# A change to a kernel

A Trainium2 kernel in raw Bass. Each change is traced through the code before it is run; then its result is given, and at the end why.

## The inputs

From the reference program:

~~~python
D_MODEL = 1024
BATCH = 1
SEQ = 1024
DEPTH = 2
N_MIXERS = 2
EXPAND = 2
D_INNER = EXPAND * D_MODEL
CONF_KERNEL = 31
HEADDIM = 64
SSD_HEADS = D_INNER // HEADDIM
SSD_GROUPS = 4
D_STATE = 128
SSD_CONV = 5
CHUNK = 128
SSD_CONV_DIM = D_INNER + 2 * SSD_GROUPS * D_STATE
SSD_IN = D_INNER + SSD_CONV_DIM + 2 * SSD_HEADS
N_CONF_LAYERS = (DEPTH + 1) // 2
N_SSD_LAYERS = DEPTH // 2
EPS = 1e-5
kernel_name = "bidir_conformer_ssd_hybrid"
_drawn_inputs = setup_inputs
def setup_inputs(seed: int = 0) -> dict:
    key = jax.random.key(seed)
    ks = jax.random.split(key, 20)
    f32 = jnp.float32
    NC, NS = N_CONF_LAYERS, N_SSD_LAYERS
    x = jax.random.normal(ks[0], (BATCH, SEQ, D_MODEL), f32)
    norm_w = 1.0 + 0.02 * jax.random.normal(ks[1], (DEPTH, D_MODEL), f32)
    final_norm_w = 1.0 + 0.02 * jax.random.normal(ks[2], (D_MODEL,), f32)
    cm_w_in = jax.random.normal(ks[3], (NC, D_MODEL, 3 * D_INNER), f32) * D_MODEL ** -0.5
    cm_dw_w = jax.random.normal(ks[4], (NC, CONF_KERNEL, D_INNER), f32) * CONF_KERNEL ** -0.5
    cm_dw_b = 0.02 * jax.random.normal(ks[5], (NC, D_INNER), f32)
    cm_ln_w = 1.0 + 0.02 * jax.random.normal(ks[6], (NC, D_INNER), f32)
    cm_ln_b = 0.02 * jax.random.normal(ks[7], (NC, D_INNER), f32)
    cm_w_out = jax.random.normal(ks[8], (NC, D_INNER, D_MODEL), f32) * D_INNER ** -0.5
    ssd_w_in = jax.random.normal(ks[9], (NS, D_MODEL, SSD_IN), f32) * D_MODEL ** -0.5
    ssd_conv_w = jax.random.normal(ks[10], (NS, SSD_CONV, SSD_CONV_DIM), f32) * SSD_CONV ** -0.5
    ssd_conv_b = 0.02 * jax.random.normal(ks[11], (NS, SSD_CONV_DIM), f32)
    u = jax.random.uniform(ks[12], (NS, 2, SSD_HEADS), f32)
    dt0 = jnp.exp(u * (math.log(0.1) - math.log(0.001)) + math.log(0.001))
    ssd_dt_bias = dt0 + jnp.log(-jnp.expm1(-dt0))
    ssd_A_log = jnp.log(jax.random.uniform(ks[13], (NS, 2, SSD_HEADS), f32, 1.0, 16.0))
    ssd_D = 1.0 + 0.1 * jax.random.normal(ks[14], (NS, SSD_HEADS), f32)
    ssd_norm_w = 1.0 + 0.02 * jax.random.normal(ks[15], (NS, D_INNER), f32)
    ssd_w_out = jax.random.normal(ks[16], (NS, D_INNER, D_MODEL), f32) * D_INNER ** -0.5
    return {"x": x, "norm_w": norm_w, "final_norm_w": final_norm_w,
            "cm_w_in": cm_w_in, "cm_dw_w": cm_dw_w, "cm_dw_b": cm_dw_b,
            "cm_ln_w": cm_ln_w, "cm_ln_b": cm_ln_b, "cm_w_out": cm_w_out,
            "ssd_w_in": ssd_w_in, "ssd_conv_w": ssd_conv_w, "ssd_conv_b": ssd_conv_b,
            "ssd_dt_bias": ssd_dt_bias, "ssd_A_log": ssd_A_log, "ssd_D": ssd_D,
            "ssd_norm_w": ssd_norm_w, "ssd_w_out": ssd_w_out}
def setup_inputs(seed=0):
    import zlib
    import numpy as np
    out = dict(_drawn_inputs(seed))
    spreads = {}
    factors = {'final_norm_w': 2.783,
     'cm_dw_b': 3.303,
     'cm_ln_w': 5.369,
     'cm_ln_b': 6.457,
     'ssd_conv_b': 2.683,
     'ssd_norm_w': 3.952}
    for name, (base, spread) in spreads.items():
        noise = np.random.default_rng([zlib.crc32(name.encode()), seed]).standard_normal(out[name].shape)
        drawn = base * np.exp(spread * noise) if base else spread * noise
        out[name] = __import__('jax').numpy.asarray(drawn.astype(out[name].dtype))
    for name, factor in factors.items():
        out[name] = (out[name] * factor).astype(out[name].dtype)
    return out
~~~

## The kernel

This version passes the check below. Parts that the changes do not touch are left out, as marked.

~~~python
from contextlib import ExitStack
import concourse.bass as bass
from concourse import mybir
F = mybir.dt.float32
R = mybir.dt.float32r
ALU = mybir.AluOpType
ACT = mybir.ActivationFunctionType
P = 128
D = 1024
S = 1024
E = 2048
KD = D // P
KE = E // P
T = S // P
TAPS = 31
PAD = (TAPS - 1) // 2
CTAPS = 5
CPAD = (CTAPS - 1) // 2
H = 32
HD = 64
G = 4
# ... lines 22 to 31 stand in the diff
N_OUT1 = 3 * KE
N_DT = N_OUT1 + KE
N_XBC = N_DT + 1
N_Z = N_XBC + NXBC
N_OUT2 = N_Z + KE
N_END = N_OUT2 + KE
V_DWB, V_LNW, V_LNB, V_CB, V_SNW = 0, KE, 2 * KE, 3 * KE, 3 * KE + NXBC
NV = V_SNW + KE
C_NAMES = ["ident", "upto", "from_", "ones", "mean", "neg_f", "neg_b", "pick"]
def loop(engine, n, body):
    body(0)
    with engine.Fori(1, n) as i:
        body(i)
def later(i):
    return not isinstance(i, int) or i > 0
def program(nc, wst, x, cvec, dww, cw, rows, srow, cst, out):
    with ExitStack() as ctx:
        def sb(name, shape, dt=F):
            return ctx.enter_context(nc.sbuf_tensor(name, shape, dt))
        def sem(name):
            return ctx.enter_context(nc.semaphore(name))
        def dram(name, shape):
            return nc.dram_tensor(name, shape, F, kind="Internal").ap()
        z1_d = dram("z1_d", [KE, P, S])
        h_d = dram("h_d", [T, P, D])
        xs_d = dram("xs_d", [T, P, E])
        bc_d = dram("bc_d", [T, P, 3, G, P])
        z2_d = dram("z2_d", [T, P, E])
# ... lines 60 to 66 stand in the diff
        pickR = sb("pickR", [P, 2 * H], R)
        c_f = {n: sb("c_" + n, [P, P if n != "pick" else 2 * H]) for n in C_NAMES}
        vec = sb("vec", [P, NV])
        taps = sb("taps", [P, KE * TAPS])
        ctaps = sb("ctaps", [P, NXBC * CTAPS])
        hrow = sb("hrow", [P, 5 * H])
        tap4 = sb("tap4", [P, 4 * TAPS])
        stat = sb("stat", [P, 64])
# ... lines 75 to 83 stand in the diff
        used = [0]
        def at(off, *shape):
            n = 1
            for s in shape:
                n *= s
            assert off + n <= AR, (off, shape)
            v = arena[:, off:off + n]
            names = "abcd"[:len(shape)]
            if len(shape) > 1:
                v = v.rearrange(f"p ({' '.join(names)}) -> p {' '.join(names)}",
                                **dict(zip(names, shape)))
            return v
# ... lines 96 to 98 left out
        r_junk = at(5 * D, D)
        cv = at(0, KE, S)
        o = KE * S
# ... lines 102 to 107 stand in the diff
        zst = at(o + 2 * S, 2, S)
        csum = at(o + 4 * S, S)
        rstd = csum
        cpad = at(0, 2, CP)
        csil = at(2 * CP, 2, S)
        stg = at(2 * CP + 2 * S, 2, T, P)
        z2b = at(2 * CP + 4 * S, T, HALF)
        dtt = at(2 * CP + 8 * S, 6, HALF)
        a2 = at(2 * CP + 8 * S + 6 * HALF, T, 2, 2 * H)
# ... lines 117 to 147 left out
        ps = ctx.enter_context(nc.psum_tensor("ps", [P, 8, HALF], F))
        c_ld = sem("c_ld")
# ... lines 150 to 159 left out
        r_hi = [sem(f"r{l}_hi") for l in range(2)]
        r_lo = [sem(f"r{l}_lo") for l in range(2)]
        a_fill, a_evac, a_um, a_tap, a_conv, a_cv, a_csum = (
# ... lines 163 to 168 stand in the diff
            sem(n) for n in ("l_mean", "l_xc", "l_sq", "l_var", "l_std", "l_rstd"))
        n_mul, n_silu, n_y = sem("n_mul"), sem("n_silu"), sem("n_y")
        n_zs = sem("n_zs")
# ... lines 172 to 194 left out
        s_ya, s_tb, s_ad, s_xD, s_dd, s_g = (sem(n) for n in ("s_ya", "s_tb", "s_ad", "s_xD", "s_dd", "s_g"))
        s_xf, s_stt, s_sd, s_S, s_tr, s_te = (sem(n) for n in ("s_xf", "s_stt", "s_sd", "s_S", "s_tr", "s_te"))
# ... lines 197 to 202 left out
        mm = nc.tensor.matmul
# ... lines 204 to 212 left out
        def _(sp):
            def wload(n, i=0, per=0):
                if not isinstance(i, int) or n + per * i >= 2:
                    sp.wait_ge(w_lo, n + per * i - 1)
                if isinstance(i, int):
                    src = wst[n + per * i]
                else:
                    src = wst[bass.ds(n + per * i, 1)].rearrange("a p w -> (a p) w")
                sp.dma_start(wraw[:, n % 2], src).then_inc(w_raw[n % 2], 16)
            def norm_loads(l, src):
                for t in range(T):
# ... lines 224 to 226 left out
                    if l == 0 and t == 1:
                        wload(0)
                        wload(1)
            norm_loads(0, x)
            def z_store(i, b, fills):
# ... lines 232 to 260 stand in the diff
                for t in range(T):
                    sp.wait_ge(o_h[0], T * h + t + 1)
                    sp.dma_start(h_d[t, :, HALF * h:HALF * (h + 1)], xres[:, t]).then_inc(h_st[h], 16)
                sp.wait_ge(h_st[h], 16 * T)
                if h == 0:
                    sp.dma_start(xres[:], x.rearrange("t p d -> p t d")[:, :, HALF:D]).then_inc(xr_ld[1], 16)
                    for n in range(N_OUT1 + 12, N_DT + 3):
                        wload(n)
            norm_loads(1, h_d)
            wload(N_DT + 3)
            def stores(n, b, what):
                sp.wait_ge(b_te, 4 * n + 2 * b + 2)
                dst = xs_d.rearrange("t p e -> p t e")[:, :, bass.ds((2 * n + b) * P, P)]
# ... lines 274 to 345 left out
        def _(act):
# ... lines 347 to 359 left out
            def split(n, i=0, per=0, free=None):
                act.wait_ge(w_raw[n % 2], 16 * (n // 2 + (per // 2) * i + 1))
                if free is not None:
                    act.wait_ge(*free)
                nc.scalar.copy(wh[:, n % 2], wraw[:, n % 2]).then_inc(w_hi, 1)
# ... lines 365 to 382 left out
            def conv_out(p):
                for b in range(2):
                    for h in range(2):
                        i = 2 * p + b
                        act.wait_ge(a_conv, 4 * p + 2 * b + h + 1)
                        dst = arena[:, bass.ds(i * S + HALF * h, HALF)]
                        nc.scalar.activation(dst, ps[:, 4 + 2 * b + h], ACT.Identity,
                                             bias=vec[:, bass.ds(V_DWB + i, 1)]).then_inc(a_cv, 1)
            def evac(m, i, per, kind, tile):
                n = m + per * i
                for h in range(2):
                    act.wait_ge(a_fill, 2 * n + h + 1)
                    src = ps[:, (2 * m + h) % 4]
                    if kind != "z" and later(tile):
                        act.wait_ge(a_um, 2 * tile - 1 + h)
                    if kind == "g":
                        nc.scalar.activation(sigb[:, h], src, ACT.Sigmoid).then_inc(a_evac, 1)
                    elif kind == "v":
                        nc.scalar.copy(vb[:, h], src).then_inc(a_evac, 1)
                    else:
                        zi, b = tile
                        if later(zi):
                            act.wait_ge(z_st[b], 16 * zi)
                        nc.scalar.copy(zst[:, b, HALF * h:HALF * (h + 1)], src).then_inc(a_evac, 1)
            def block_step(m, i, per, kind, tile):
# ... lines 408 to 439 stand in the diff
            def y_hi(l, m, src, scale):
                if m >= YR:
                    act.wait_ge(*tile_done(l, m - YR))
                if scale is None:
                    nc.scalar.copy(xTh[:, m % YR], src).then_inc(o_hi[l], 1)
                else:
                    nc.scalar.activation(y2h[:, m % YR].rearrange("p (t s) -> p t s", t=T), src, ACT.Copy,
# ... lines 447 to 452 stand in the diff
                if m < KE:
# ... lines 454 to 459 stand in the diff
            act.wait_ge(o_lo[0], 2 * KE)
            act.dma_start(r_w[:], rows[1:2, :].to_broadcast([P, D])).then_inc(rw_ld[1], 16)
# ... lines 462 to 467 left out
            def evac_sil(j, b, n2):
                for h in range(2):
                    act.wait_ge(b_fill, 4 * j + 2 * b + h + 1)
                    if h == 0 and later(j):
# ... lines 472 to 475 left out
            def sil(j, b):
                act.wait_ge(b_tap, CTAPS * (2 * j + b + 1))
                nc.scalar.activation(csil[:, b], ps[:, 2 + 2 * b:4 + 2 * b].rearrange("p a s -> p (a s)"),
                                     ACT.Silu).then_inc(b_sil, 1)
# ... lines 480 to 554 left out
            def chunk(c2):
                for b in range(2):
# ... lines 557 to 561 left out
                    for u in range(16):
# ... lines 563 to 566 left out
                        for e in range(4):
                            col = d * H + 4 * hq + e
                            last = nc.scalar.activation(Lb[:, u % 4, e], ps[:, 3 + u % 2, P * e:P * (e + 1)],
# ... lines 570 to 591 left out
        def _(pool):
            tt = nc.gpsimd.tensor_tensor
            def split(n, i=0, per=0):
                pool.wait_ge(w_hi, n + per * i + 1)
                tt(wl[:, n % 2], wraw[:, n % 2], wh[:, n % 2].bitcast(F), ALU.subtract).then_inc(w_lo, 1)
            nc.gpsimd.memset(stat[:, 63:64], -0.5).then_inc(cr2, 1)
            nc.gpsimd.memset(csum, 0.0).then_inc(cr2, 1)
            nc.gpsimd.memset(upad, 0.0).then_inc(a_pad, 1)
            def norm(l):
                for t in range(T):
                    pool.wait_ge(r_ss[l], t + 1)
                    nc.gpsimd.tensor_scalar(stat[:, 16 + t:17 + t], stat[:, t:t + 1], 1.0 / D, EPS,
                                            ALU.mult, ALU.add).then_inc(r_rs[l], 1)
# ... lines 605 to 607 left out
                    tt(stat[:, 32 + t:33 + t], stat[:, 16 + t:17 + t], stat[:, 63:64], ALU.pow).then_inc(r_rs[l], 1)
            norm(0)
            split(0)
            split(1)
            pool.wait_ge(a_pad, 1)
            def add_tile(i):
                pool.wait_ge(a_cv, 2 * i + 2)
                pool.wait_ge(a_csum, i) if later(i) else pool.wait_ge(cr2, 2)
                tt(csum, csum, arena[:, bass.ds(i * S, S)], ALU.add).then_inc(a_csum, 1)
            def make_u(i, slot, evacs):
                if later(i - 3):
                    pool.wait_ge(a_conv, 2 * i - 6)
                for h in range(2):
# ... lines 621 to 654 stand in the diff
                m -= YR - 1
                if m >= 0 and m % 2 == 1:
                    split(N_OUT1 + m // 2 + 2)
# ... lines 658 to 660 left out
            def xside(j):
                for b in range(2):
                    split(N_XBC + 1 + b, j, 2)
            loop(pool, KE // 2, xside)
# ... lines 665 to 669 left out
            for r, c in enumerate(range(T - 1, 0, -1)):
# ... lines 671 to 676 left out
                tt(xb_s.rearrange("p (h e) -> p h e", h=H), xs_s[:, b].rearrange("p (h e) -> p h e", h=H),
                   bcast(coef_s[:, c, H:2 * H], HD), ALU.mult).then_inc(p_xb, 1)
# ... lines 679 to 736 left out
            for t in range(T):
# ... lines 738 to 741 left out
                tt(stat[:, 32 + t:33 + t], stat[:, 16 + t:17 + t], stat[:, 63:64], ALU.pow).then_inc(f_rs, 1)
        @block.vector
        def _(dve):
            tt, ts, stt = nc.vector.tensor_tensor, nc.vector.tensor_scalar, nc.vector.scalar_tensor_tensor
            def norm(l):
                def lo(t):
                    for q in range(2):
                        dve.wait_ge(r_hi[l], 2 * t + q + 1)
                        cols = (slice(None), slice(4 * q, 4 * q + 4), slice(t * P, (t + 1) * P))
                        tt(xTl[cols], ps[:, 2 * (t % 2) + q].rearrange("p (k s) -> p k s", k=4),
                           xTh[cols].bitcast(F), ALU.subtract).then_inc(r_lo[l], 1)
                for t in range(T):
# ... lines 754 to 758 left out
                    stt(r_n[:, t % 2], r_x[:, t % 2], stat[:, 32 + t:33 + t], r_w, ALU.mult,
                        ALU.mult).then_inc(r_xn[l], 1)
# ... lines 761 to 764 left out
            def conv(q):
                dve.wait_ge(c_ld, 16 * (len(C_NAMES) + 4))
                if later(q):
                    dve.wait_ge(a_conv, 8 * q)
                nc.vector.tensor_copy(tap4[:], taps[:, bass.ds(q * 4 * TAPS, 4 * TAPS)]).then_inc(a_tap4, 1)
# ... lines 770 to 803 stand in the diff
            dve.wait_ge(l_rstd, 2)
            def mul(k):
                tt(cv[:, k], cv[:, k], rstd, ALU.mult).then_inc(n_mul, 1)
            def y_lo(l, m, src, scale):
                dve.wait_ge(o_hi[l], m + 1)
                if scale is None:
                    tt(xTl[:, m % YR], src, xTh[:, m % YR].bitcast(F), ALU.subtract).then_inc(o_lo[l], 1)
                else:
                    yh, yl = (v[:, m % YR].rearrange("p (t s) -> p t s", t=T) for v in (y2h, y2l))
                    stt(yl, src, scale, yh.bitcast(F), ALU.mult, ALU.subtract).then_inc(o_lo[l], 1)
            for k in range(LOOK + 1):
                mul(k)
            def residual(h):
                dve.wait_ge(xr_ld[h], 16)
                for t in range(T):
                    dve.wait_ge(o_t[0], T * h + t + 1)
                    tt(xres[:, t], ps[:, t], xres[:, t], ALU.add).then_inc(o_h[0], 1)
# ... lines 821 to 852 left out
            def taps5(j, b):
                i = 2 * j + b
                acc = ps[:, 2 + 2 * b:4 + 2 * b].rearrange("p a s -> p (a s)")
# ... lines 856 to 964 left out
            def residual2(h):
# ... lines 966 to 968 left out
                for t in range(T):
                    dve.wait_ge(o_t[1], T * h + t + 1)
                    cols = hf[:, t, HALF * h:HALF * (h + 1)]
# ... lines 972 to 985 left out
        def _(pe):
# ... lines 987 to 990 left out
            def norm(l):
                for t in range(T):
                    pe.wait_ge(r_xn[l], t + 1)
                    for q in range(2):
                        if t >= 2:
                            pe.wait_ge(r_lo[l], 2 * (t - 2) + q + 1)
                        for k in range(4):
                            last = nc.tensor.transpose(ps[:, 2 * (t % 2) + q, P * k:P * (k + 1)],
                                                       r_n[:, t % 2, P * (4 * q + k):P * (4 * q + k + 1)],
                                                       c_f["ident"][:])
                        last.then_inc(r_ps[l], 1)
            def by_channel(n, h, bank, sem_):
                cols = slice(HALF * h, HALF * (h + 1))
                for k in range(KD):
                    wc = slice(P * k, P * (k + 1))
                    last = mm3(ps[:, bank], wh[:, n % 2, wc], wl[:, n % 2, wc], xTh[:, k, cols], xTl[:, k, cols],
                               k == 0, k == KD - 1)
                last.then_inc(sem_, 1)
            pe.wait_ge(c_ld, 16 * (len(C_NAMES) + 4))
            norm(0)
            pe.wait_ge(r_lo[0], 2 * T)
            def conf_block(m, i=0, per=0):
                pe.wait_ge(w_lo, m + per * i + 1)
                for h in range(2):
                    f = 2 * m + h
# ... lines 1016 to 1039 stand in the diff
                        for kk in range(2):
                            m = KE * h + 2 * kp + kk
                            if kk == 0:
                                pe.wait_ge(w_lo, n0 + KE // 2 * h + kp + 1)
                            pe.wait_ge(o_lo[l], m + 1)
                            for t in range(T):
# ... lines 1046 to 1053 stand in the diff
                                yh, yl = ((xTh, xTl), (y2h, y2l))[l]
                                ys = 2 * parity(kp) + kk
                                last = mm3(ps[:, t], yh[:, ys, tc], yl[:, ys, tc], wh[:, s_, wc], wl[:, s_, wc],
                                           first and kk == 0, final and kk == 1)
                                if final and kk == 1:
                                    last.then_inc(o_t[l], 1)
                            if not (final and kk == 1):
                                last.then_inc(o_mm[l], 1)
                    par = [0]
                    def parity(kp):
                        return par[0]
                    par[0] = 0
                    pair(0, first=True)
                    with pe.Fori(0, KE // 4 - 1) as i:
                        par[0] = 1
                        pair(2 * i + 1)
                        par[0] = 0
# ... lines 1071 to 1077 stand in the diff
            s_ = N_DT % 2
            for t in range(T):
                for k in range(KD):
                    tc, wc = slice(P * t, P * (t + 1)), slice(2 * H * k, 2 * H * (k + 1))
                    last = mm3(ps[:, 7, 2 * H * t:2 * H * (t + 1)], xTh[:, k, tc], xTl[:, k, tc],
                               wh[:, s_, wc], wl[:, s_, wc], k == 0, k == KD - 1)
            last.then_inc(d_ps, 1)
            def fill(j, b):
                i = 2 * j + b
                pe.wait_ge(w_lo, N_XBC + i + 1)
                for h in range(2):
                    if later(j) or b:
                        pe.wait_ge(b_evac, 2 * i + h - 1)
                    by_channel(N_XBC + b, h, h, b_fill)
            def turn(done, b, sil_count, evac_count):
                pe.wait_ge(b_sil, sil_count)
                for h in range(2):
                    if evac_count is not None:
                        pe.wait_ge(b_te, evac_count + h)
                    for t in range(4):
                        last = nc.tensor.transpose(ps[:, 6 + h, P * t:P * (t + 1)],
                                                   csil[:, b, P * (4 * h + t):P * (4 * h + t + 1)], c_f["ident"][:])
                    last.then_inc(b_tr, 1)
# ... lines 1101 to 1117 left out
            for u in range(2):
# ... lines 1119 to 1122 left out
                for d, tri in enumerate(("upto", "from_")):
                    for c in range(4):
                        last = mm(ps[:, 4 + d, P * c:P * (c + 1)],
# ... lines 1126 to 1165 left out
            def chunk(c2):
                for b in range(2):
# ... lines 1168 to 1198 left out
                    def inside(hq):
# ... lines 1200 to 1211 left out
                        if hq % 2:
                            pe.wait_ge(s_xD, 4 * c + g + 1)
                            last = mm(ps[:, 5 + g % 2], c_f["ident"][:], xD[:, g % 2], start=False, stop=True,
# ... lines 1215 to 1230 left out
                    for g in range(G):
                        last = mm(ps[:, 0, P * g:P * (g + 1)], bc_s[:, b, 0, g], bc_s[:, b, 1, g], start=True, stop=True)
# ... lines 1233 to 1247 left out
            def turn_y(c, i):
                pe.wait_ge(s_g, 4 * c + i + 1)
                if i:
                    pe.wait_ge(s_te, 4 * c + i)
                else:
                    pe.wait_ge(s_S, 4 * c + 4)
                for n in range(4):
                    j = 4 * i + n
                    last = nc.tensor.transpose(ps[:, 7, P * n:P * (n + 1)], z_s[:, P * j:P * (j + 1)], c_f["ident"][:])
                last.then_inc(s_tr, 1)
            chunk(0)
            with pe.Fori(1, T // 2 - 1) as c2:
                chunk(c2)
# ... lines 1261 to 1267 stand in the diff
    from concourse.bass_utils import run_bass_kernel_spmd
    f = {k: np.asarray(v) for k, v in inputs.items()}
    def by_channel(w):
        return w.reshape(KD, P, -1, P).transpose(2, 1, 0, 3).reshape(-1, P, W)
    def by_token(w, cols=HALF):
        k = w.shape[0] // P
        return w.reshape(k // 2, 2, P, -1, cols).transpose(3, 0, 2, 1, 4).reshape(-1, P, 2 * cols)
# ... lines 1275 to 1283 stand in the diff
    order = list(range(KE)) + [KE + k * G + g for g in range(G) for k in range(2)]
    w_xbc = by_channel(s_in[:, E:E + nx])[order]
    w_dt = np.zeros((1, P, W), np.float32)
# ... lines 1287 to 1293 left out
    dww = f["cm_dw_w"][0].reshape(TAPS, KE, P).transpose(2, 1, 0).reshape(P, -1)
# ... lines 1295 to 1312 left out
    program(nc, out=out, cst=cst, **aps)
    r = run_bass_kernel_spmd(nc, [arrays], core_ids=[0])
    return r.results[0]["out_dram"].reshape(1, S, D)
~~~

## The check

Each version is built for the chip and then run in the instruction-level simulator with its race detector on. The run must end, and the outputs must be finite and agree with the reference within bounds. A version can fail by a data race, a semaphore race, a deadlock, NaN or inf, wrong values, a read of memory that it has not written, or a refusal by the build. The simulator fills memory that was never written with NaN and refuses most reads of bytes that still belong to an earlier tile. The race detector takes semaphore waits and drains, with what follows from them, as order. Queue order serves between TensorE's matmuls and transposes, except in the row-tile case below; on another engine it does not order a compute instruction's write after an earlier compute instruction's read, whatever the distance. It also counts as data races, when nothing orders them, two engines on one PSUM bank and 32-partition quadrant, reads included; two matmuls from different row tiles of one tiling mode into one bank and quadrant; and two Pool instructions in which different Q7 cores both read or both write the same 16 partitions, the cores being counted from each operand's start partition. A wait on an engine's compute instruction covers its earlier compute instructions. Most reads of SBUF or PSUM bytes last written under another tensor's name are refused, padding included.

## Change 1, to the kernel above

~~~diff
--- before.py
+++ after.py
@@ -22,10 +22,18 @@
 NXBC = KE + 2 * G
 EPS = 1e-5
 HALF = 512
-ZLAG = 4
+FIRST = [("g", 0), ("v", 0), ("g", 1), ("v", 1), ("g", 2), ("v", 2), ("g", 3), ("v", 3), ("z", 0), ("z", 1)]
+STEP = [("g", 0), ("v", 0), ("g", 1), ("v", 1), ("z", 0), ("g", 2), ("v", 2), ("g", 3), ("v", 3), ("z", 1)]
+NB = len(STEP)
+STEPS = KE // 4 - 1
+NZ = 2 * (STEPS + 1)
+ZL = KE - 2
 LOOK = 4
 YR = 4
 W = KD * P
+PTAPS = 4
+EARLY = 1
+PTAPS0 = 1
 UP = S + 2 * PAD + 2
 CP = S + 2 * CPAD
 N_CONF = 0
@@ -60,7 +68,6 @@
         wraw = sb("wraw", [P, 2, W])
         wh = sb("wh", [P, 2, W], R)
         wl = sb("wl", [P, 2, W], R)
-        acs_hl = sb("acs_hl", [P, T, P], R)
         acs_hi = sb("acs_hi", [P, 4, P], R)
         identR = sb("identR", [P, P], R)
         negR = sb("negR", [P, 2, P], R)
@@ -75,9 +82,11 @@
         arow = sb("arow", [P, 2 * H])
         AR = 26250
         with ExitStack() as first:
+            ptmp = first.enter_context(nc.sbuf_tensor("ptmp", [P, S], F))
             xTh = first.enter_context(nc.sbuf_tensor("xTh", [P, KD, S], R))
             xTl = first.enter_context(nc.sbuf_tensor("xTl", [P, KD, S], R))
             arena = first.enter_context(nc.sbuf_tensor("arena", [P, AR], F))
+        acs_hl = sb("acs_hl", [P, T, P], R)
         keep = sb("keep", [P, T, E])
         y2h = sb("y2h", [P, YR, S], R)
         y2l = sb("y2l", [P, YR, S], R)
@@ -102,6 +111,7 @@
         upad = at(o, 4, UP)
         xres = at(o, T, HALF)
         o += 4 * UP
+        gate = at(o, 2, S)
         sigb = at(o, 2, HALF)
         vb = at(o + S, 2, HALF)
         sqb = at(o, 2, S)
@@ -163,6 +173,8 @@
             sem(n) for n in ("a_fill", "a_evac", "a_um", "a_tap", "a_conv", "a_cv", "a_csum"))
         a_tap4 = sem("a_tap4")
         a_pad = sem("a_pad")
+        p_prod = sem("p_prod")
+        p_tap = sem("p_tap")
         z_st = [sem("z_st0"), sem("z_st1")]
         z_ld = [sem("z_ld0"), sem("z_ld1")]
         l_mean, l_xc, l_sq, l_var, l_std, l_rstd = (
@@ -232,29 +244,37 @@
                 sp.wait_ge(a_evac, fills)
                 dst = z1_d[i] if isinstance(i, int) else z1_d[bass.ds(i, 1)].rearrange("a p s -> (a p) s")
                 sp.dma_start(dst, zst[:, b]).then_inc(z_st[b], 16)
-            for m in range(2 * ZLAG):
+            for m, (kind, b) in enumerate(FIRST):
                 wload(m + 2)
-            def conf(p):
-                for b in range(2):
-                    for j in range(3):
-                        wload(2 * ZLAG + 3 * b + j + 2, p, 6)
-                    z_store(2 * p + b, b, 4 * ZLAG + 12 * p + 6 * b + 6)
-            loop(sp, KE // 2 - 2, conf)
-            for t in range(ZLAG):
-                wload(6 * KE // 2 - ZLAG + t + 2)
-                z_store(KE - ZLAG + t, t % 2, 6 * KE - 2 * ZLAG + 2 * t + 2)
-            for b in range(2):
-                sp.wait_ge(z_st[b], 16 * KE // 2)
-            for k in range(2):
-                sp.dma_start(zst[:, k], z1_d[k]).then_inc(z_ld[k], 16)
+                if kind == "z":
+                    z_store(b, b, 2 * m + 2)
+            def conf(q):
+                for j, (kind, b) in enumerate(STEP):
+                    wload(NB + j + 2, q, NB)
+                    if kind == "z":
+                        z_store(2 * q + 2 + b, b, 2 * NB * (q + 1) + 2 * j + 2)
+            loop(sp, STEPS, conf)
+            for t in range(NZ, KE):
+                wload(2 * KE + t + 2)
+                if t < ZL:
+                    z_store(t, t % 2, 4 * KE + 2 * t + 2)
+            def gate_load(k):
+                sp.wait_ge(z_st[k % 2], 16 * (k // 2 + 1))
+                sp.dma_start(gate[:, k % 2], z1_d[k]).then_inc(z_ld[k % 2], 16)
             sp.wait_ge(a_conv, 2 * KE)
             sp.dma_start(xres[:], x.rearrange("t p d -> p t d")[:, :, 0:HALF]).then_inc(xr_ld[0], 16)
+            sp.wait_ge(l_var, KE)
+            for k in range(2):
+                gate_load(k)
+            z_store(ZL, 0, 6 * KE - 2)
             for k in range(KE):
+                if k == 3:
+                    z_store(KE - 1, 1, 6 * KE)
                 if k + 2 < KE:
                     sp.wait_ge(n_y, k + 1)
-                    sp.dma_start(zst[:, k % 2], z1_d[k + 2]).then_inc(z_ld[k % 2], 16)
-                if k in (0, 1) or k % 2 == 0 and k >= LOOK + YR:
-                    wload(N_OUT1 + 2 + (k if k < 2 else 2 + (k - LOOK - YR) // 2))
+                    gate_load(k + 2)
+                if k in (3, 4) or k % 2 == 0 and k >= LOOK + YR:
+                    wload(N_OUT1 + (k - 1 if k < 5 else 4 + (k - LOOK - YR) // 2))
             for h in range(2):
                 for n in (range(N_OUT1 + 4 + (KE - LOOK - YR) // 2, N_OUT1 + 12), ())[h]:
                     wload(n)
@@ -408,32 +428,33 @@
                 if not (m == 0 and per == 0):
                     split(m + 1, i, per, free=(a_fill, 2 * (m + per * i)))
                 evac(m, i, per, kind, tile)
-            for tile in range(ZLAG):
-                for j in range(2):
-                    block_step(2 * tile + j, 0, 0, "gv"[j], tile)
+            for m, (kind, tile) in enumerate(FIRST):
+                block_step(m, 0, 0, kind, tile if kind != "z" else (0, tile))
             conv_out(0)
-            def conf(p):
-                for b in range(2):
-                    for j in range(3):
-                        block_step(2 * ZLAG + 3 * b + j, p, 6, "gvz"[j], 2 * p + ZLAG + b if j < 2 else (p, b))
-                conv_out(p + 1)
-            loop(act, KE // 2 - 2, conf)
-            for t in range(ZLAG):
-                block_step(3 * KE - ZLAG + t, 0, 0, "z", (KE // 2 - 2 + t // 2, t % 2))
+            def conf(q):
+                for j, (kind, r) in enumerate(STEP):
+                    block_step(NB + j, q, NB, kind, 4 * q + 4 + r if kind != "z" else (q + 1, r))
+                    if j in (4, 9):
+                        conv_out(2 * q + (1 if j == 4 else 2))
+            loop(act, STEPS, conf)
+            for t in range(NZ, ZL):
+                block_step(2 * KE + t, 0, 0, "z", (t // 2, t % 2))
             conv_out(KE // 2 - 1)
             for k in range(KE):
                 act.wait_ge(l_xc, k + 1)
                 if k >= 2:
                     act.wait_ge(l_var, k - 1)
                 nc.scalar.square(sqb[:, k % 2], cv[:, k]).then_inc(l_sq, 1)
-            split(N_OUT1 + 1, free=(a_fill, 6 * KE))
+            split(2 * KE + ZL + 1, free=(a_fill, 2 * (2 * KE + ZL)))
             act.wait_ge(l_var, KE)
             for h in range(2):
-                nc.scalar.activation(rstd[:, HALF * h:HALF * (h + 1)], ps[:, 2 + h], ACT.Sqrt,
+                nc.scalar.activation(rstd[:, HALF * h:HALF * (h + 1)], ps[:, 6 + h], ACT.Sqrt,
                                      bias=EPS).then_inc(l_std, 1)
+            evac(2 * KE + ZL, 0, 0, "z", (ZL // 2, 0))
+            split(N_OUT1, free=(a_fill, 6 * KE - 2))
             def silu_y(k):
                 act.wait_ge(z_ld[k % 2], 16 * (k // 2 + 1))
-                nc.scalar.activation(zst[:, k % 2], zst[:, k % 2], ACT.Silu).then_inc(n_zs, 1)
+                nc.scalar.activation(gate[:, k % 2], gate[:, k % 2], ACT.Silu).then_inc(n_zs, 1)
                 act.wait_ge(n_mul, k + 1)
                 nc.scalar.activation(cv[:, k], cv[:, k], ACT.Silu, scale=vec[:, V_LNW + k:V_LNW + k + 1],
                                      bias=vec[:, V_LNB + k:V_LNB + k + 1]).then_inc(n_silu, 1)
@@ -447,6 +468,7 @@
                                          scale=scale).then_inc(o_hi[l], 1)
             for k in range(LOOK):
                 silu_y(k)
+            act.wait_ge(a_fill, 6 * KE)
             for m in range(2 * KE + YR - 1):
                 if m + LOOK < KE:
                     silu_y(m + LOOK)
@@ -454,6 +476,10 @@
                     act.wait_ge(n_y, m + 1)
                 if m < 2 * KE:
                     y_hi(0, m, cv[:, m % KE], None)
+                if m == 0:
+                    evac(3 * KE - 1, 0, 0, "z", (ZL // 2, 1))
+                if m == 1:
+                    split(N_OUT1 + 1, free=(a_fill, 6 * KE))
                 m -= YR - 1
                 if m >= 0 and m % 2 == 1:
                     split(N_OUT1 + m // 2 + 2, free=tile_done(0, m))
@@ -621,34 +647,59 @@
                     pool.wait_ge(a_evac, evacs + h + 1)
                     tt(upad[:, slot, PAD + HALF * h:PAD + HALF * (h + 1)], sigb[:, h], vb[:, h],
                        ALU.mult).then_inc(a_um, 1)
-            for i in range(ZLAG):
-                if i:
-                    split(2 * i + 1)
-                split(2 * i + 2)
-                make_u(i, i, 4 * i + 2)
-            add_tile(0)
-            add_tile(1)
+            def first_taps(i, k0, k1):
+                slot, acc = i % 4, cv[:, i]
+                before = PTAPS * i - (PTAPS - PTAPS0 if i else 0)
+                for k in range(k0, min(k1, PTAPS if i else PTAPS0)):
+                    wk = taps[:, i * TAPS + k:i * TAPS + k + 1].to_broadcast([P, S])
+                    if k == 0:
+                        pool.wait_ge(a_um, 2 * i + 2)
+                        tt(acc, upad[:, slot, 0:S], wk, ALU.mult).then_inc(p_tap, 1)
+                    else:
+                        pool.wait_ge(p_tap, before + k)
+                        tt(ptmp[:], upad[:, slot, k:k + S], wk, ALU.mult).then_inc(p_prod, 1)
+                        pool.wait_ge(p_prod, before + k - i)
+                        tt(acc, acc, ptmp[:], ALU.add).then_inc(p_tap, 1)
+            pool.wait_ge(c_ld, 16 * (len(C_NAMES) + 4))
+            for m, (kind, i) in enumerate(FIRST):
+                if m:
+                    split(m + 1)
+                if kind == "v":
+                    make_u(i, i, 2 * m)
+                    first_taps(i, 0, EARLY)
+                elif 0 < m <= 8:
+                    first_taps(m // 2 - 1, EARLY, PTAPS)
             def conf(q):
-                for r in range(4):
-                    for j in range(3):
-                        split(2 * ZLAG + 3 * r + j + 1, q, 12)
-                        if j == 1:
-                            make_u(4 * q + ZLAG + r, r, 4 * ZLAG + 24 * q + 6 * r + 2)
-                    if r % 2:
-                        add_tile(4 * q + r + 1)
-                        add_tile(4 * q + r + 2)
-            loop(pool, KE // 4 - 1, conf)
-            for t in range(ZLAG):
-                split(3 * KE - ZLAG + t + 1)
-            add_tile(KE - 2)
-            add_tile(KE - 1)
-            split(N_OUT1 + 1)
+                late = None
+                for j, (kind, r) in enumerate(STEP):
+                    split(NB * (q + 1) + j + 1)
+                    i = 4 * q + 4 + r
+                    if kind == "v":
+                        make_u(i, r, 2 * NB * (q + 1) + 2 * j)
+                        first_taps(i, 0, EARLY)
+                        late = i
+                    elif late is not None:
+                        first_taps(late, EARLY, PTAPS)
+                        late = None
+                    if j in (2, 7):
+                        add_tile(4 * q + (j > 2) * 2)
+                        add_tile(4 * q + (j > 2) * 2 + 1)
+            for q in range(STEPS):
+                conf(q)
+            for t in range(NZ, ZL):
+                split(2 * KE + t + 1)
+                if t == NZ + 1:
+                    add_tile(KE - 4)
+                    add_tile(KE - 3)
+            split(2 * KE + ZL + 1)
+            split(N_OUT1)
             def y_tile(k):
                 pool.wait_ge(n_silu, k + 1)
                 pool.wait_ge(n_zs, k + 1)
-                tt(cv[:, k], cv[:, k], zst[:, k % 2], ALU.mult).then_inc(n_y, 1)
+                tt(cv[:, k], cv[:, k], gate[:, k % 2], ALU.mult).then_inc(n_y, 1)
             for k in range(LOOK):
                 y_tile(k)
+            split(N_OUT1 + 1)
             for m in range(2 * KE + YR - 1):
                 if m + LOOK < KE:
                     y_tile(m + LOOK)
@@ -770,34 +821,52 @@
                 dve.wait_ge(a_tap4, q + 1)
                 for pp in range(2):
                     p = 2 * q + pp
-                    base = 2 * TAPS * p
+                    base = 2 * (TAPS - PTAPS - 1) * p + (PTAPS - PTAPS0 if later(p) else 0)
                     def w(b, k):
                         return tap4[:, (2 * pp + b) * TAPS + k:(2 * pp + b) * TAPS + k + 1]
-                    for b in range(2):
+                    def acc(b):
+                        return ps[:, 4 + 2 * b:6 + 2 * b].rearrange("p a s -> p (a s)")
+                    def first(b):
                         i = 2 * p + b
+                        k = PTAPS if later(i) else PTAPS0
                         dve.wait_ge(a_um, 2 * i + 2)
+                        dve.wait_ge(p_tap, PTAPS * (i + 1) - (PTAPS - PTAPS0))
+                        if later(p):
+                            dve.wait_ge(a_cv, 4 * p - 4 + 2 * b + 2)
+                        stt(acc(b), upad[:, 2 * pp + b, k:k + S], w(b, k), arena[:, bass.ds(i * S, S)],
+                            ALU.mult, ALU.add).then_inc(a_tap, 1)
+                    def tap(b, k, before):
+                        dve.wait_ge(a_tap, base + before)
+                        stt(acc(b), upad[:, 2 * pp + b, k:k + S], w(b, k), acc(b), ALU.mult, ALU.add).then_inc(a_tap, 1)
+                    def last(b, before):
+                        dve.wait_ge(a_tap, base + before)
+                        k = TAPS - 1
                         for h in range(2):
-                            if later(p):
-                                dve.wait_ge(a_cv, 4 * p - 4 + 2 * b + h + 1)
-                            ts(ps[:, 4 + 2 * b + h], upad[:, 2 * pp + b, HALF * h:HALF * (h + 1)], w(b, 0), None,
-                               ALU.mult).then_inc(a_tap, 1)
-                    for k in range(1, TAPS - 1):
+                            half = ps[:, 4 + 2 * b + h]
+                            stt(half, upad[:, 2 * pp + b, k + HALF * h:k + HALF * (h + 1)], w(b, k), half, ALU.mult,
+                                ALU.add).then_inc(a_conv, 1)
+                    if later(p):
+                        first(0)
+                        first(1)
+                        for k in range(PTAPS + 1, TAPS - 1):
+                            for b in range(2):
+                                tap(b, k, 2 * (k - PTAPS - 1) + b + 1)
                         for b in range(2):
-                            dve.wait_ge(a_tap, base + (2 * (b + 1) if k == 1 else 4 + 2 * (k - 2) + b + 1))
-                            acc = ps[:, 4 + 2 * b:6 + 2 * b].rearrange("p a s -> p (a s)")
-                            stt(acc, upad[:, 2 * pp + b, k:k + S], w(b, k), acc, ALU.mult, ALU.add).then_inc(a_tap, 1)
-                    for b in range(2):
-                        dve.wait_ge(a_tap, base + 4 + 2 * (TAPS - 3) + b + 1)
-                        for h in range(2):
-                            acc = ps[:, 4 + 2 * b + h]
-                            k = TAPS - 1
-                            stt(acc, upad[:, 2 * pp + b, k + HALF * h:k + HALF * (h + 1)], w(b, k), acc, ALU.mult,
-                                ALU.add).then_inc(a_conv, 1)
+                            last(b, 2 * (TAPS - PTAPS - 2) + b + 1)
+                    else:
+                        done = 0
+                        for b in range(2):
+                            first(b)
+                            done += 1
+                            for k in range((PTAPS if b else PTAPS0) + 1, TAPS - 1):
+                                tap(b, k, done)
+                                done += 1
+                            last(b, done)
             loop(dve, KE // 4, conv)
             dve.wait_ge(l_mean, 2)
             dve.wait_ge(a_cv, 2 * KE)
             for k in range(KE):
-                tt(cv[:, k], cv[:, k], ps[:, 0:2].rearrange("p a s -> p (a s)"), ALU.subtract).then_inc(l_xc, 1)
+                tt(cv[:, k], cv[:, k], ps[:, 4:6].rearrange("p a s -> p (a s)"), ALU.subtract).then_inc(l_xc, 1)
             for h in range(2):
                 dve.wait_ge(l_std, h + 1)
                 nc.vector.reciprocal(rstd[:, HALF * h:HALF * (h + 1)], rstd[:, HALF * h:HALF * (h + 1)]).then_inc(l_rstd, 1)
@@ -1016,24 +1085,29 @@
                     if f >= 4:
                         pe.wait_ge(a_evac, f + 2 * per * i - 3)
                     by_channel(m, h, f % 4, a_fill)
-            for m in range(2 * ZLAG):
+            for m in range(len(FIRST)):
                 conf_block(m)
-            def conf(p):
-                for m in range(6):
-                    conf_block(2 * ZLAG + m, p, 6)
-            loop(pe, KE // 2 - 2, conf)
-            for m in range(3 * KE - ZLAG, 3 * KE):
+            def conf(q):
+                for j in range(NB):
+                    conf_block(NB + j, q, NB)
+            loop(pe, STEPS, conf)
+            for m in range(2 * KE + NZ, 2 * KE + ZL):
                 conf_block(m)
-            pe.wait_ge(a_csum, KE)
-            pe.wait_ge(a_evac, 6 * KE)
+            pe.wait_ge(a_csum, KE - 2)
+            pe.wait_ge(a_cv, 2 * KE)
             for h in range(2):
-                mm(ps[:, h], c_f["mean"][:], csum[:, HALF * h:HALF * (h + 1)], start=True, stop=True).then_inc(l_mean, 1)
+                cols = slice(HALF * h, HALF * (h + 1))
+                mm(ps[:, 4 + h], c_f["mean"][:], csum[:, cols], start=True, stop=False)
+                mm(ps[:, 4 + h], c_f["mean"][:], cv[:, KE - 2, cols], start=False, stop=False)
+                mm(ps[:, 4 + h], c_f["mean"][:], cv[:, KE - 1, cols], start=False, stop=True).then_inc(l_mean, 1)
             for k in range(KE):
                 pe.wait_ge(l_sq, k + 1)
                 for h in range(2):
-                    last = mm(ps[:, 2 + h], c_f["mean"][:], sqb[:, k % 2, HALF * h:HALF * (h + 1)],
+                    last = mm(ps[:, 6 + h], c_f["mean"][:], sqb[:, k % 2, HALF * h:HALF * (h + 1)],
                               start=k == 0, stop=k == KE - 1)
                 last.then_inc(l_var, 1)
+            for m in range(2 * KE + ZL, 3 * KE):
+                conf_block(m)
             def out_product(l, n0, bank_free):
                 for h in range(2):
                     def pair(kp, first=False, final=False):
@@ -1046,8 +1120,8 @@
                                 if first and kk == 0:
                                     if h:
                                         pe.wait_ge(o_h[l], t + 1)
-                                    elif t == 0:
-                                        bank_free()
+                                    elif t in (0, 2):
+                                        bank_free(t)
                                 tc = slice(P * t, P * (t + 1))
                                 wc = slice(HALF * kk, HALF * (kk + 1))
                                 s_ = (n0 + KE // 2 * h + parity(kp)) % 2
@@ -1071,7 +1145,12 @@
                         pair(2 * i + 2)
                     par[0] = 1
                     pair(KE // 2 - 1, final=True)
-            out_product(0, N_OUT1, lambda: (pe.wait_ge(l_std, 2), pe.wait_ge(a_cv, 2 * KE)))
+            def conf_banks(t):
+                pe.wait_ge(a_evac, 6 * KE - 2 + t)
+                if t == 0:
+                    pe.wait_ge(l_std, 2)
+                    pe.wait_ge(l_xc, KE)
+            out_product(0, N_OUT1, conf_banks)
             norm(1)
             pe.wait_ge(w_lo, N_DT + 1)
             pe.wait_ge(r_lo[1], 2 * T)
@@ -1261,7 +1340,7 @@
             chunk(T // 2 - 1)
             for i in range(4):
                 turn_y(T - 1, i)
-            out_product(1, N_OUT2, lambda: (pe.wait_ge(s_te, 4 * T), pe.wait_ge(s_dd, 4 * T)))
+            out_product(1, N_OUT2, lambda t: t == 0 and (pe.wait_ge(s_te, 4 * T), pe.wait_ge(s_dd, 4 * T)))
 def kernel(**inputs):
     import numpy as np
     import concourse.bacc as bacc
@@ -1275,9 +1354,9 @@
     w_in = by_channel(f["cm_w_in"][0]).reshape(3, KE, P, W)
     v, g, z = w_in
     stream = []
-    for i in range(KE + ZLAG):
-        stream += [g[i], v[i]] if i < KE else []
-        stream += [z[i - ZLAG]] if i >= ZLAG else []
+    for kind, i in (FIRST + [(kind, i + (4 if kind != "z" else 2) + (4 if kind != "z" else 2) * q)
+                             for q in range(STEPS) for kind, i in STEP] + [("z", i) for i in range(NZ, KE)]):
+        stream.append({"g": g, "v": v, "z": z}[kind][i])
     w_in = np.stack(stream)
     s_in = f["ssd_w_in"][0]
     nx = E + 2 * G * P
~~~

### Trace

1. The hunks, in the diff's order.
 - Constants: FIRST and STEP replace ZLAG; KE=16 gives NB=10, STEPS=3, NZ=8, ZL=14.
 - `acs_hl` moves behind the `first` stack and `ptmp` enters it.
 - `gate` is a new arena view; `p_prod` and `p_tap` are new semaphores.
 - SP: new weight, z store and gate load order.
 - ACT: new block order; the last two z blocks come after the statistics, which move to banks 6 and 7.
 - Pool: `first_taps` computes leading taps into `cv[:, i]`; `csum` stops at tile 13.
 - DVE: the conv starts from Pool's partial sum; the mean is read from banks 4 and 5.
 - PE: new block order, mean of three matmuls, `conf_banks`.
 - Host: the stream follows the new order.

2. Space. `ptmp` is 1024*4 = 4096 bytes and `acs_hl` is 8*128*4 = 4096, so what leaves before `first` comes back inside it; `xTh` and `keep` keep their addresses, and `acs_hl` now lies on `ptmp`. Are its bytes read under the old name? Its accessors are not printed. The old version needed it written before reading, and its use belongs to the SSD part, long after the last Pool tap, which the conv chain orders. Net growth is zero.

3. Arena views. UP=1056, so o = 16384+4224 = 20608. `gate` covers 20608..22656, exactly `sqb`, and `sigb` plus `vb`. `zst` is 22656..24704 and `csum` 24704..25728, below 26250.

4. Stream. FIRST holds g,v 0..3 and z 0,1. Step q adds g,v 4q+4+r and z 2q+2+r, ending at tile 15 and z 7. Then z 8..15. That is 10+30+8 = 48 = N_OUT1. The host adds 4+4q and 2+2q, the same indices. per=10 is even, so slots n%2 hold, and 20q%4=0 keeps the fill banks.

5. Weight slots. The last `block_step` is m=45 and splits 46. `split(2 * KE + ZL + 1, ...)` is 47 with a_fill 92, blocks 0..45 done; split 48 waits 94 and split 49 waits 96. Each is the block n-2 that used the slot. Pool splits 41..46, 47, 48, then 49: the same order. SP loads 42..49; `wload(49)` waits w_lo 48, Pool's split 47, which follows ACT's squares. Do squares need SP? They need `l_xc` and `l_var` from DVE and PE, which need no later load. Loads 50 and 51 at k=3,4, then 52..55, then 56: contiguous.

6. z stores. `z_store(2 * q + 2 + b, b, 2 * NB * (q + 1) + 2 * j + 2)` counts block 10(q+1)+j exactly; q=0, j=4 gives 30. In evac, tile (q+1, r) waits 16(q+1), the earlier stores of that parity; (7,0) and (7,1) wait 112. Stores of one parity are thus one at a time.

7. Pool taps. For i≥1, before=4i-3. Tile 0 contributes one `p_tap` and no `p_prod`. Tile 1, k=1: wait p_tap 2, product, wait p_prod 1+1-1=1, add. Tile 5, k=3: before 17, p_tap 20, p_prod 15: tiles 1..4 made 12, plus three. Tile 15, k=3: before 57, p_prod 45. Each product waits for the previous add, so `ptmp` is not overwritten under a read. The operands are SBUF; the zero-step weight operand is taken from `taps`, covered by the c_ld wait that DVE uses.

8. Does the early write to `cv[:, 0..5]` meet the norm's buffers, `r_junk` at 5120 among them? Tile 0 waits a_um 2, hence an evacuation, hence a fill, which PE issues after `norm(0)` and `pe.wait_ge(r_lo[0], 2 * T)`. ACT's sums reached Pool through `r_ss`, and DVE's reads precede `r_xn`. Lines 96 to 98 are left out, but every use by `norm(0)` lies before that point.

9. `upad` reuse. Tile i overwrites slot i%4 after a_conv 2i-6, all of tile i-4. DVE took that tile only after `p_tap` 4(i-4)+1, so Pool's reads are included.

10. DVE counts. Pair 0: tile 0 gives 1 + taps 2..29 = 29, tile 1 gives 1 + taps 5..29 = 26, total 55. Later pairs give 2+50 = 52. base = 52p+3, which is 55 for p=1. For k=6, b=0 the wait is base+3, tap 5 of b=0. The last waits base+51 and base+52. Accumulator reuse waits a_cv 4p-4+2b+2, both halves of tile 2(p-1)+b. `first` reads two SBUF tensors from partition 0 and writes fp32 PSUM, which is legal; ACT overwrites `cv` tile i only after `a_conv`.

11. Can the four engines lock? q=0: `add_tile(0)` at Pool j=2 needs conv_out(0), before ACT's q=0. conv_out(1) at ACT j=4 needs tiles 2,3, whose taps end at FIRST m=6 and m=8. conv_out(2) at j=9 needs tiles 4,5: taps at Pool j=2 and j=4. `make_u(6)` at j=6 needs a_conv 6, tile 2, which needs only conv_out(0). q=2: make_u(14) needs a_conv 22, tile 10, pair 5, needing conv_out(4) from the end of q=1. Tiles 12,13 are added after conv_out(6). conv_out(7) closes.

12. Statistics. PE waits `a_csum` 14 and `a_cv` 32, so csum holds tiles 0..13 and matmuls add 14 and 15: all sixteen. Bank 4 is started once and finished before bank 5. DVE changes `cv` only after l_mean 2. Banks 4..7 have been evacuated by then; ACT's z evacuations touch 0..3, and PE waits f-3 there. So no two engines share a bank without an order between them.

13. The tail. `gate_load(0)` waits l_var 16, so every `sqb` read is done. ACT does evac 46 before silu 0, so SP's `z_store(14)` returns. SP k=2 loads gate 4 after n_y 3. ACT m=0: silu 4, y_hi, evac 47. SP k=3 stores z 15 after a_evac 96, then loads gate 5 after n_y 4. ACT m=1: silu 5, y_hi, split 49. Pool, waiting in split 49 after y_tile(3), goes on to y_tile(4). No cycle appears; the order of later `mul` calls on DVE is in left-out lines, and mul(5) needs at most y_lo(0), available after m=0. gate_load 14 and 15 wait z_st 128, all eight stores.

14. `xTh` is still the operand of block 47 when `y_hi` wants slot 0. `act.wait_ge(a_fill, 6 * KE)` precedes that loop, and `y_lo` follows `o_hi`, so `xTl` is protected too.

15. Output banks. At t=0 PE waits a_evac 94 (banks 0,1), l_std 2 and l_xc 16 (banks 4..7); at t=2, 96 (banks 2,3). ACT reaches evac 47 without needing PE's product. The second product calls its lambda with t=2 harmlessly.

16. Weighing: no fault is found. The riskiest new access is Pool's partial sum in `cv[:, i]` read by DVE, closed by `dve.wait_ge(p_tap, PTAPS * (i + 1) - (PTAPS - PTAPS0))`. Next is `gate` over `sqb`, closed by `sp.wait_ge(l_var, KE)`. Remaining risk lies in left-out lines. The forecast is a pass.

Verdict before the run: it passes the check (chance of passing: 88 in 100).

### Result

The version passed the check.

## Why change 1 passed

A near version was refused by the build:

~~~text
ValueError: I-2899: Engine Pool is invalid for TensorScalarPtr instruction. Must be DVE. A scalar_tensor_tensor runs only on the Vector engine (DVE), and the compiler refuses the program. Use nc.vector.scalar_tensor_tensor
  line 1365, in kernel: program(nc, out=out, cst=cst, **aps)
  line 601, in program: @block.gpsimd
  line 652, in _: first_taps(i, 0, EARLY)
  line 644, in first_taps: nc.gpsimd.scalar_tensor_tensor(acc, upad[:, slot, k:k + S], wk, acc, ALU.mult,
~~~

From that version to this one (the hunks that bear on the fault; 15 others are left out):

~~~diff
--- before.py
+++ after.py
@@ -83,7 +83,9 @@
         AR = 26250
         with ExitStack() as first:
+            ptmp = first.enter_context(nc.sbuf_tensor("ptmp", [P, S], F))
             xTh = first.enter_context(nc.sbuf_tensor("xTh", [P, KD, S], R))
             xTl = first.enter_context(nc.sbuf_tensor("xTl", [P, KD, S], R))
             arena = first.enter_context(nc.sbuf_tensor("arena", [P, AR], F))
+        acs_hl = sb("acs_hl", [P, T, P], R)
         keep = sb("keep", [P, T, E])
         y2h = sb("y2h", [P, YR, S], R)
@@ -171,4 +174,5 @@
         a_tap4 = sem("a_tap4")
         a_pad = sem("a_pad")
+        p_prod = sem("p_prod")
         p_tap = sem("p_tap")
         z_st = [sem("z_st0"), sem("z_st1")]
@@ -636,12 +652,13 @@
                 before = PTAPS * i - (PTAPS - PTAPS0 if i else 0)
                 for k in range(k0, min(k1, PTAPS if i else PTAPS0)):
-                    wk = taps[:, i * TAPS + k:i * TAPS + k + 1]
+                    wk = taps[:, i * TAPS + k:i * TAPS + k + 1].to_broadcast([P, S])
                     if k == 0:
                         pool.wait_ge(a_um, 2 * i + 2)
-                        nc.gpsimd.tensor_scalar(acc, upad[:, slot, 0:S], wk, None, ALU.mult).then_inc(p_tap, 1)
+                        tt(acc, upad[:, slot, 0:S], wk, ALU.mult).then_inc(p_tap, 1)
                     else:
                         pool.wait_ge(p_tap, before + k)
-                        nc.gpsimd.scalar_tensor_tensor(acc, upad[:, slot, k:k + S], wk, acc, ALU.mult,
-                                                       ALU.add).then_inc(p_tap, 1)
+                        tt(ptmp[:], upad[:, slot, k:k + S], wk, ALU.mult).then_inc(p_prod, 1)
+                        pool.wait_ge(p_prod, before + k - i)
+                        tt(acc, acc, ptmp[:], ALU.add).then_inc(p_tap, 1)
             pool.wait_ge(c_ld, 16 * (len(C_NAMES) + 4))
             for m, (kind, i) in enumerate(FIRST):
~~~

The likeliest break is the instruction that Pool uses to add a leading tap. The near version wrote `nc.gpsimd.scalar_tensor_tensor(acc, upad[:, slot, k:k + S], wk, acc, ALU.mult,` in `first_taps`. The build refused it: "Engine Pool is invalid for TensorScalarPtr instruction. Must be DVE." The deciding rule, that a `scalar_tensor_tensor` runs only on the Vector engine, comes from that message.

The refused call stands in the `else` branch, so the first one is a tap with `k = 1`, reached through `first_taps(i, 0, EARLY)`. With `EARLY = 1`, as in this version, that call would stop after `k == 0`, so the near version's `EARLY` must have been larger. Its constants are not printed, so the tile is not known.

This version splits the tap into two plain `tensor_tensor` instructions. The weight becomes a zero-step operand, `.to_broadcast([P, S])`. The product goes to `ptmp`, and `tt(acc, acc, ptmp[:], ALU.add)` adds it. DVE keeps its own `stt`, where the instruction is legal.

The split brings a new scratch tile and two new dependencies. `pool.wait_ge(p_prod, before + k - i)` orders the product before the add. `pool.wait_ge(p_tap, before + k)`, which the near version already had, orders the earlier add before the next product overwrites `ptmp`. For tile 15, `k = 3`, these are 45 and 60, which match the counts. No run shows the split without these waits (not run).

The trace in hindsight. The forecast was right. Step 7 decided most of it: it recounted the `p_tap` and `p_prod` chain (15 for tile 5, 45 for tile 15) and found `ptmp` protected. On legality, step 7 said only that the operands are SBUF; it did not ask which instructions Pool accepts, the rule the near version broke. Step 16 ranked DVE's `p_tap` wait as riskiest instead. Step 8 (lines 96 to 98), step 2 (the unprinted accessors of `acs_hl`) and step 13 (the later `mul` calls) rested on left-out lines. The pass settles all three for the simulator, along with the build's acceptance of the broadcast operand on Pool. It settles nothing about the chip.

To carry over. When multiply-add work moves from the Vector engine to Pool, check that Pool accepts each instruction: the build refuses `scalar_tensor_tensor` there. If it is split into a product and an add, count the waits that guard the scratch tile in both directions.
